# A change to a kernel

A Trainium2 kernel in raw Bass. Each change is traced through the code before it is run; then its result is given, and at the end why.

## The inputs

From the reference program:

~~~python
D_MODEL = 1024
BATCH = 1
SEQ = 256
DEPTH = 1
GRID_W = 64
CTX_LEN = 256
HEAD_DIM = 64
N_Q_HEADS = 8
N_KV_HEADS = 2
Q_PER_KV = N_Q_HEADS // N_KV_HEADS
ATTN_WIDTH = N_Q_HEADS * HEAD_DIM
KV_WIDTH = N_KV_HEADS * HEAD_DIM
WINDOW = 128
BLOCK = 128
ROPE_BASE = 10000.0
ROPE_PAIRS = HEAD_DIM // 4
CONV_WIDTH = D_MODEL // 2
CONV_K = 3
PEER_HEADS = 8
PEER_KEY_DIM = 256
PEER_N_KEYS = 128
PEER_N_EXPERTS = PEER_N_KEYS * PEER_N_KEYS
PEER_TOPK = 16
PEER_CHUNK = 128
N_MOD = 6
EPS = 1e-6
NEG_INF = -1e30
PROJ_SIZES = (ATTN_WIDTH, KV_WIDTH, KV_WIDTH, CONV_WIDTH, CONV_WIDTH, CONV_WIDTH, D_MODEL, D_MODEL)
PROJ_WIDTH = sum(PROJ_SIZES)
PROJ_SPLITS = tuple(int(s) for s in np.cumsum(PROJ_SIZES)[:-1])
KV_START = ATTN_WIDTH
KV_END = ATTN_WIDTH + 2 * KV_WIDTH
DEPTH_2 = 2
N_HEADS = 16
N_KV_HEADS_2 = 4
ROT_DIM = HEAD_DIM // 4
ROPE_THETA = 500000.0
MOBA_BLOCK = 256
MOBA_TOPK = 3
MOBA_QCHUNK = 32
D_FF = 2816
CONV_W = 3
N_A = DEPTH_2 // 2
N_B = DEPTH_2 - N_A
def setup_inputs(seed=0):
    out = dict(first_inputs(seed))
    for name, value in second_inputs(seed + 1).items():
        if name != "x":
            out[name + "_2"] = value
    return out
def setup_inputs(seed=0):
    import zlib
    import numpy as np
    out = dict(_drawn_inputs(seed))
    spreads = {}
    factors = {'attn_sink': 8.0,
     'attn_norm_2': 8.0,
     'kv_norm_2': 8.0,
     'sinks_b_2': 61.225,
     'ffn_norm_2': 4.712,
     'conv_b_2': 8.0,
     'final_norm_2': 8.316}
    for name, (base, spread) in spreads.items():
        noise = np.random.default_rng([zlib.crc32(name.encode()), seed]).standard_normal(out[name].shape)
        drawn = base * np.exp(spread * noise) if base else spread * noise
        out[name] = jnp.asarray(drawn.astype(out[name].dtype))
    for name, factor in factors.items():
        out[name] = (out[name] * factor).astype(out[name].dtype)
    return out
~~~

## The kernel

This version passes the check below. Parts that the changes do not touch are left out, as marked.

~~~python
from contextlib import ExitStack
import numpy as np
import concourse.bass as bass
from concourse import mybir
F32 = mybir.dt.float32
F32R = mybir.dt.float32r
U32 = mybir.dt.uint32
I32 = mybir.dt.int32
ALU = mybir.AluOpType
ACT = mybir.ActivationFunctionType
AX = mybir.AxisListType
P = 128
T = 256
TB = T // P
D = 1024
KT = D // P
HD = 64
EPS = 1e-6
NEG = -1e30
# ... lines 20 to 22 left out
CONV_TILES = 4
W_IN_CHUNKS = [2, 0, 1] + list(range(3, 17))
MOD_TILES = 6 * KT
# ... lines 26 to 28 left out
DOT_TILES = list(range(2 * KT, 3 * KT)) + list(range(4 * KT, 5 * KT)) + list(range(3 * KT, 4 * KT)) + list(range(5 * KT, 6 * KT))
DOTS_MIXED = 3 * KT
ROWS_1 = len(MODS_PE)
PEER_HEADS = 8
N_KEYS = 128
TOPK = 16
CHOSEN = PEER_HEADS * TOPK
# ... lines 36 to 38 left out
FF_TILES = D_FF // P
FF_STEPS = FF_TILES // 2
CONV_W = 3
LAYERS = 2
SLOTS = 3
CHUNK = 2048
WIDE = 256
ROWS = TB * CHOSEN
PAIR = 2 * D
RING = 8 + TB
DIAGS = 3
PAIRS = 8 * TOPK + 8
GROUPS = TB * PEER_HEADS
LEAD = 2
# ... lines 53 to 58 stand in the diff
C_FREQ = C_MEAN + P
C_EPS = C_FREQ + 1
# ... lines 61 to 71 left out
V_BMOD = 16
# ... lines 73 to 76 left out
V_KVN = V_CONV1 + CONV_W * CONV_TILES
V_FINAL2 = V_KVN + KT
V_ATTN = P
V_FFN = V_ATTN + LAYERS * KT
V_CONVB = V_FFN + LAYERS * KT
V_CONVW = 2 * P
V_END = V_CONVW + LAYERS * CONV_W * 2 * FF_TILES
def shape_constants():
# ... lines 85 to 110 left out
    low, up, strict = (np.where(v, 0.0, NEG) for v in (k <= q, k >= q, k > q))
# ... lines 112 to 115 left out
class Steps:
    def __init__(self, eng, sem):
        self.eng, self.sem, self.n = eng, sem, 0
        self.before = 0
    def mark(self, ins):
        ins.then_inc(self.sem, 1)
        self.n = self.n + 1
# ... lines 123 to 133 left out
def build(nc, a, out):
    ctx = ExitStack()
    with ctx:
        def sb(name, shape, dt=F32):
            return ctx.enter_context(nc.sbuf_tensor(name, shape, dt))
        def sem(name):
            return ctx.enter_context(nc.semaphore(name))
        const = sb("const", [P, C_END])
        vcol = sb("vcol", [P, V_END])
# ... lines 143 to 147 left out
        mod = sb("mod", [P, MOD_TILES, 2])
# ... lines 149 to 165 left out
        _, f_high, f_low = over(("before_f", [P, 44 * T], F32), ("f_high", [P, KT, T], F32R),
                                ("f_low", [P, KT, T], F32R))
        arena = sb("arena", [P, 64 * T])
        xT = sb("xT", [P, KT, T])
# ... lines 170 to 183 left out
        diag = sb("diag", [P, DIAGS, P])
# ... lines 185 to 204 left out
        banks = ctx.enter_context(nc.psum_tensor("banks", [P, 8, 512], F32))
        def region(tiles, at):
            return arena[:, at:at + tiles * T].rearrange("p (k t) -> p k t", k=tiles)
# ... lines 208 to 220 left out
        kdup2 = region(KV_HEADS_2, 36 * T)
# ... lines 222 to 224 left out
        ring = [arena[:, s * PAIR:(s + 1) * PAIR] for s in range(8)]
        ring += [t[:, :, :].rearrange("p b d -> p (b d)") for t in (tok_a, tok_b)]
        keysT = cT[:, :, :].rearrange("p k t -> p (k t)").rearrange("p (h n) -> p h n", n=P)
        mod_sum = spare[:, 0:len(MODS_DVE) * 2 * WIDE].rearrange("p (n s w) -> p n s w", n=len(MODS_DVE), s=2)
        dot_tiles = [region(4, 56 * T), region(4, 60 * T), hT[:, 0:4, :], hT[:, 4:8, :]]
        dot_tiles = [t.rearrange("p k t -> p (k t)") for t in dot_tiles]
# ... lines 231 to 237 stand in the diff
        peer_acc = hT[:, :, :].rearrange("p (b k) t -> p b (k t)", b=TB)
        ident = const[:, C_IDENT:C_IDENT + P]
# ... lines 240 to 256 left out
        tile_in, tile_used = [sem(f"tile_in{i}") for i in range(4)], sem("tile_used")
        gates_ready = sem("gates_ready")
        scaled, h_ready = sem("scaled"), sem("h_ready")
# ... lines 260 to 264 left out
        h_rounded, shifted, shifted_x = sem("h_rounded"), sem("shifted"), sem("shifted_x")
# ... lines 266 to 277 left out
        x_part = sem("x_part")
# ... lines 279 to 283 left out
        row_in = [sem(f"row_in{s}") for s in range(RING)]
        row_used = sem("row_used")
        dot_ready, gelu_ready, share_ready = sem("dot_ready"), sem("gelu_ready"), sem("share_ready")
        coef_ready, diag_ready = sem("coef_ready"), sem("diag_ready")
        acc_ready, acc_turned, acc_read = sem("acc_ready"), sem("acc_turned"), sem("acc_read")
# ... lines 289 to 292 left out
        gate_made, value_made = sem("gate_made"), sem("value_made")
# ... lines 294 to 300 stand in the diff
        row_root, row_inverse = sem("row_root"), sem("row_inverse")
# ... lines 302 to 372 left out
        def normed(norm, tiles=KT):
            return norm * KT // 2 + (tiles + 1) // 2
# ... lines 375 to 381 left out
        def add(src, used, kts=KT, split=True):
# ... lines 383 to 432 left out
        def ffn_split(l, kind, i, last=False):
            base = 2 * ffn_plan[l]["split"]
            if kind == "down":
                return base + 4 + 6 * i + (0 if last else 4)
            return base + (0 if kind == "gate" else 2) + (6 * i - 2 if not isinstance(i, int) or i > 0 else 0)
# ... lines 438 to 480 left out
                def ffn_down(i, slot=slots[2]):
                    rows = a["w_down_2"][bass.ds(i * P + l * FF_STEPS * P, P), :]
                    load(slot, rows, (down_made, i + (f0 + 1)))
# ... lines 484 to 498 left out
        def _(pe):
# ... lines 500 to 542 left out
            def norm_sum(src=hT):
                nonlocal norms
                for k in range(KT):
                    if k % 2 == 0:
                        pe.wait_ge(norm_squares, (norms * KT + k) // 2 + 1)
                    mm = nc.tensor.matmul(norm_bank(norms), averaging, src[:, k, :], start=(k == 0),
                                          stop=(k == KT - 1))
                mm.then_inc(norm_sums, 1)
                norms += 1
# ... lines 552 to 751 left out
            for i, c in enumerate(mix_chunks):
# ... lines 753 to 759 stand in the diff
                if h >= 2:
# ... lines 761 to 768 left out
            def turn_h2(g):
                if g >= 2:
                    pe.wait_ge(h2_read, g - 1)
                for j in range(4):
                    kt = 4 * (g % 2) + j
# ... lines 774 to 790 left out
            def turn_back(b):
                pe.wait_ge(acc_ready, 2 * (b + 1))
                if b > 0:
# ... lines 794 to 810 stand in the diff
                    if at == HALF_AT:
# ... lines 812 to 814 left out
                    if at == KEYS_AT:
# ... lines 816 to 822 stand in the diff
                def rotate():
# ... lines 824 to 833 left out
                for (kind, c), chunk in zip(proj2[l], proj2_chunks[l]):
                    norm = None
                    if l == 0 and (kind, c) == ("q", 0):
                        norm = 2
                    if l == 1:
                        norm = {("k", 0): 4, ("q", 0): 5}.get((kind, c))
# ... lines 840 to 871 left out
                slots, f0 = ffn_plan[l]["slots"], l * FF_STEPS
                def ffn_up(i, first=False):
                    for s, made, taken in ((0, gate_made, gate_taken), (1, value_made, value_taken)):
                        if not (first and l == 0):
                            pe.wait_ge(taken, i + f0)
                        for j in range(2):
                            pe.wait_ge(w_split, ffn_split(l, ("gate", "value")[s], i) + (j + 1))
                            wh, wl = (t[:, slots[s], :].rearrange("p (k n) -> p k n", k=KT)[:, :, j * P:(j + 1) * P]
                                      for t in (whigh, wlow))
                            for k in range(KT):
                                if first and s == 0 and j == 0 and k % 2 == 0:
                                    pe.wait_ge(h_ready, normed((3, 6)[l], k + 2))
# ... lines 884 to 890 left out
                def down_pair(i, kk, last):
                    pe.wait_ge(w_split, ffn_split(l, "down", i, last) + (kk + 1))
                    weights = (t[:, slots[0 if last else 2], :].rearrange("p (k n) -> p k n", k=2)[:, kk, :]
                               for t in (whigh, wlow))
                    return tuple(weights), tuple(t[:, bass.ds(i * 2 + kk, 1), :].rearrange("p a t -> p (a t)")
                                                 for t in (g_high, g_low))
                def ffn_down(i, first=False, last=False):
                    pe.wait_ge(ff_ready, i + (f0 + 1))
                    for kk in range(2):
                        (wh, wl), (gh, gl) = down_pair(i, kk, last)
                        for t in range(KT):
                            for n, (w, g) in enumerate(((wh, gh), (wh, gl), (wl, gh))):
                                mm = nc.tensor.matmul(banks[:, t // 2, (t % 2) * T:(t % 2 + 1) * T],
                                                      w[:, t * P:(t + 1) * P], g,
# ... lines 905 to 910 stand in the diff
                            nc.tensor.matmul(banks[:, 2 * b + k // 4, (k % 4) * P:(k % 4 + 1) * P],
                                             xT[:, k, b * P:(b + 1) * P], ident, start=(k % 4 == 0), stop=False,
                                             skip_group_check=True)
                def down_rows(i, b, kk, last):
                    (wh, wl), (gh, gl) = down_pair(i, kk, last)
                    for g, w in ((gh, wh), (gh, wl), (gl, wh)):
                        for half in range(2):
                            mm = nc.tensor.matmul(banks[:, 2 * b + half, :], g[:, b * P:(b + 1) * P],
                                                  w[:, half * 512:(half + 1) * 512], start=False,
                                                  stop=(last and kk == 1), skip_group_check=True)
                    return mm
                def ffn_down_rows(i, last=False):
                    pe.wait_ge(ff_ready, i + (f0 + 1))
# ... lines 924 to 932 left out
                    mm.then_inc(down_made, 1)
                ffn_up(0, True)
                ffn_up(1)
                if l == LAYERS - 1:
                    x_by_rows()
                    ffn_down_rows(0)
                    for i in range(2, FF_STEPS):
                        ffn_up(i)
                        ffn_down_rows(i - 1)
                    ffn_down_rows(FF_STEPS - 1, True)
                else:
                    ffn_down(0, True)
# ... lines 945 to 951 stand in the diff
            act.dma_start(const[:, 0:C_EARLY], a["const"][:, 0:C_EARLY]).then_inc(ident_in, 16)
            act.dma_start(vcol[:, P:], a["vectors"][:, P:V_END]).then_inc(more_in, 16)
            act.dma_start(sinks, a["vectors"][:, V_END:]).then_inc(more_in, 16)
            act.dma_start(posi, a["positions_2"]).then_inc(more_in, 16)
            def copy(dst, src):
                return nc.scalar.activation(dst, src, ACT.Copy)
            def flat(v):
                return v.rearrange("p k t -> p (k t)")
            def round_weights(slot, kts, landed_value):
                act.wait_ge(landed[slot], landed_value)
                if not isinstance(landed_value, int):
                    act.sem_inc(act_pass, 1)
                for src, dst in zip(half_views(slot, kts, wring), half_views(slot, kts, whigh)):
                    copy(dst, src).then_inc(w_rounded, 1)
# ... lines 966 to 971 left out
            def square(src, ready, count, step=1, dst=hT):
                nonlocal norms
                if norms >= 1:
                    act.wait_ge(norm_sums, norms)
                for g in range(4):
                    act.wait_ge(ready, count + (g + 1) * step)
                    nc.scalar.activation(dst[:, 2 * g:2 * g + 2, :], src[:, 2 * g:2 * g + 2, :],
                                         ACT.Square).then_inc(norm_squares, 1)
                norms += 1
            def sqrt(norm):
                act.wait_ge(norm_sums, norm + 1)
# ... lines 983 to 989 stand in the diff
                    act.wait_ge(x_part, part + g + 1)
                    for k in (2 * g, 2 * g + 1):
                        ins = nc.scalar.activation(high[:, k, :], xT[:, k, :], ACT.Copy, scale=gain[:, k:k + 1])
                    ins.then_inc(h_rounded, 1)
# ... lines 994 to 1002 left out
            nc.scalar.activation(csil[:, :, :].rearrange("p k s -> p s k"),
                                 vcol[:, V_C:V_C + 16].rearrange("p (s k) -> p s k", s=2), ACT.Silu).then_inc(cond_ready, 1)
# ... lines 1005 to 1017 left out
            def shift(dst, count, group, which, high=None):
                for k in range(KT):
                    act.wait_ge(scaled, count + k + 1)
                    ins = nc.scalar.activation(dst[:, k, :], dst[:, k, :], ACT.Identity,
                                               bias=mod[:, group * KT + k, which:which + 1])
                    ins.then_inc(shifted_x if high is not None else shifted, 1)
                    if high is not None and k % 2:
                        act.wait_ge(shifted_x, count + k + 1)
                        copy(high[:, k - 1:k + 1, :], dst[:, k - 1:k + 1, :]).then_inc(h_rounded, 1)
            def round_norm(count, src, high):
                for g in range(4):
                    act.wait_ge(scaled, count + 2 * g + 2)
                    copy(high[:, 2 * g:2 * g + 2, :], src[:, 2 * g:2 * g + 2, :]).then_inc(h_rounded, 1)
# ... lines 1031 to 1040 left out
            def exps(g):
                width = g["blocks"] * P
                act.wait_ge(max_ready, g["n"] + 1)
                for j, h in enumerate(g["heads"]):
                    part = scores[:, g["n"] % 2, j * width:(j + 1) * width]
# ... lines 1046 to 1058 left out
            def heads_out(plan, g):
# ... lines 1060 to 1064 left out
                copy(plan["high"][part], plan["o"][part]).then_inc(o_rounded, 1)
# ... lines 1066 to 1078 left out
            for slot in range(plan["slots"]):
                i, j = divmod(slot, 2)
                if j == 1 and i < 16:
# ... lines 1082 to 1086 left out
                    dst, part = dests[i]
                    act.wait_ge(proj_made, i + 1)
                    copy(flat(dst[:, 2 * part:2 * part + 2, :]), banks[:, i % 2, :]).then_inc(proj_read, 1)
# ... lines 1090 to 1118 left out
            for g in range(4):
                if g < 2:
                    round_next()
                if g >= 2:
                    for j in (2 * g - 4, 2 * g - 3):
                        act.wait_ge(merge_made, j + 1)
                        pair = slice(2 * j, 2 * j + 2)
# ... lines 1126 to 1132 stand in the diff
                act.wait_ge(ps_made, h + 1)
                copy(head_sc[:, :, h, :], banks[:, 4 + h % 2, :].rearrange("p (b n) -> p b n", b=TB)).then_inc(ps_read, 1)
# ... lines 1135 to 1149 left out
            def weights_of(g):
                act.wait_ge(best_shift, g + 1)
                part = share[:, g // PEER_HEADS, (g % PEER_HEADS) * TOPK:(g % PEER_HEADS + 1) * TOPK]
                nc.scalar.activation(part, part, ACT.Exp).then_inc(best_exp, 1)
            def spread(n):
# ... lines 1155 to 1162 left out
                if n >= DIAGS:
                    act.wait_ge(row_used, n - DIAGS + 1)
# ... lines 1165 to 1171 stand in the diff
            weights_of(0)
            weights_of(1)
            for n in range(ROWS):
# ... lines 1175 to 1181 left out
                if n % TOPK == TOPK - 1 and n // TOPK + LEAD < GROUPS:
# ... lines 1183 to 1194 stand in the diff
                    square(xT, x_part, 4)
                    norms += 1
                    for g in range(4):
                        for k in (2 * g, 2 * g + 1):
                            ins = nc.scalar.activation(cT[:, k, :], xT[:, k, :], ACT.Square,
                                                       scale=vcol[:, V_FINAL1 + k:V_FINAL1 + k + 1])
                        ins.then_inc(norm_squares, 1)
# ... lines 1202 to 1212 left out
                for n, (kind, c) in enumerate(proj2[l]):
# ... lines 1214 to 1217 left out
                    if kind == "v":
                        for b in range(TB):
                            ins = nc.scalar.activation(v2[:, b, c * WIDE:(c + 1) * WIDE],
                                                       banks[:, m % 3, b * WIDE:(b + 1) * WIDE], ACT.Copy,
                                                       scale=rcol[:, b:b + 1])
                        ins.then_inc(proj2_read, 1)
# ... lines 1224 to 1240 left out
                f0, fill, slots = l * FF_STEPS, ffn_plan[l]["fills"], ffn_plan[l]["slots"]
                bias0 = V_CONVB + l * 2 * FF_TILES
                tap0 = V_CONVW + (l * CONV_W + 2) * 2 * FF_TILES
                def begin(i, s, first):
                    taken, begun = ((gate_taken, gate_begun), (value_taken, value_begun))[s]
                    if not first:
                        act.wait_ge(ff_ready, i + f0)
                        act.sem_inc(act_pass, 1)
                    act.wait_ge(taken, i + (f0 + 1))
                    act.sem_inc(act_pass, 1)
                    for j in range(2):
                        t = i * 2 + (s * FF_TILES + j)
                        ins = nc.scalar.activation(cbuf[:, s, j, :], ubuf[:, s, j, :], ACT.Identity, bias=vcol[:, bass.ds(t + bias0, 1)],
                                                   scale=vcol[:, bass.ds(t + tap0, 1)])
# ... lines 1255 to 1261 stand in the diff
                    nc.scalar.activation(silu, tmp[:, 0, :], ACT.Silu).then_inc(silu_ready, 1)
                    if not last:
                        round_weights(slots[1], KT, (i + (fill[1] + 2)) * 16)
# ... lines 1265 to 1273 stand in the diff
                    ffn(i)
                ffn(FF_STEPS - 1, last=True)
# ... lines 1276 to 1278 left out
            for b in range(TB):
# ... lines 1280 to 1286 left out
                nc.scalar.activation(coef[:, 2 * b:2 * b + 1], coef[:, 2 * b:2 * b + 1], ACT.Identity,
                                     bias=const[:, C_EPS:C_EPS + 1], scale=1.0 / D).then_inc(row_mean, 1)
                act.wait_ge(row_mean, b + 1)
                nc.scalar.activation(rcol[:, b:b + 1], coef[:, 2 * b + 1:2 * b + 2], ACT.Sqrt,
                                     bias=coef[:, 2 * b:2 * b + 1], scale=1.0 / D).then_inc(row_root, 1)
# ... lines 1292 to 1296 left out
        def _(pool):
            for n, tile in enumerate(DOT_TILES):
                if n == 0:
                    pool.wait_ge(mod_rows, ROWS_1)
                if n == 2:
                    pool.wait_ge(h_ready, normed(1, 0))
                if n >= 4:
                    pool.wait_ge(tile_used, n - 3)
                pool.dma_start(dot_tiles[n % 4], a["w_mod_t"][(tile - 2 * KT) * P:(tile - 2 * KT + 1) * P, :]
                               ).then_inc(tile_in[n % 4], 16)
            for n in range(ROWS):
# ... lines 1308 to 1310 left out
                if n >= RING:
                    pool.wait_ge(row_used, n - RING + 1)
# ... lines 1313 to 1315 left out
                ).then_inc(row_in[n % RING], 16)
# ... lines 1317 to 1319 left out
        def _(dve):
# ... lines 1321 to 1324 left out
            def angles():
# ... lines 1326 to 1334 left out
                for part in (6.28125, 1.9340515136718750e-3, 1.2556659146e-6):
                    step.link(V.scalar_tensor_tensor(out=ang, in0=turns, scalar=-part, in1=ang, op0=ALU.mult, op1=ALU.add))
                step.link(V.tensor_scalar(ang, ang, 3.1415925, -3.1415925, ALU.min, ALU.max))
                step.link(V.tensor_scalar(turns, ang, -1.0, None, ALU.mult))
# ... lines 1339 to 1346 stand in the diff
                c = next(split_next, None)
                if c is not None:
                    low_weights(c["slot"], c["kts"], 2 * c["split"])
            def low_pair(dst, src, high):
                return V.tensor_tensor(dst, src, high.bitcast(F32), ALU.subtract)
# ... lines 1352 to 1354 left out
            def scale(dst, src, i, gain, ready, pairs=None, norm=None):
                def low(g):
                    dve.wait_ge(h_rounded, normed(norm, 2 * g + 2))
                    sl = slice(2 * g, 2 * g + 2)
                    low_pair(pairs[1][:, sl, :], dst[:, sl, :], pairs[0][:, sl, :]).then_inc(h_ready, 1)
                for k in range(KT):
                    V.scalar_tensor_tensor(out=dst[:, k, :], in0=src[:, k, :], scalar=gain[:, k:k + 1],
                                           in1=rstd[:, i % 2, :], op0=ALU.mult, op1=ALU.mult).then_inc(ready, 1)
                    if pairs is not None and k % 2 and k > 1:
# ... lines 1364 to 1376 stand in the diff
                                       banks[:, 7, 2 * first:2 * last].rearrange("p (t s) -> p t s", s=2), bias, ALU.add)
            def gains(n, group, which, norm):
                return V.scalar_tensor_tensor(out=gain1[:, n, :], in0=mod[:, group * KT:(group + 1) * KT, which],
                                              scalar=1.0, in1=vcol[:, norm:norm + KT], op0=ALU.add, op1=ALU.mult)
            def mod_by_rows(n):
                w = mod_early[MODS_DVE[n]]
                dve.wait_ge(mod_in[MODS_DVE[n]], 16)
                for k in range(KT):
                    step.settle()
                    for which in range(2):
                        total = mod_sum[:, n, which, :]
                        if k == 0:
                            ins = V.tensor_scalar(total, w[:, k, :], csil[:, k, which:which + 1], None, ALU.mult)
                        else:
                            ins = V.scalar_tensor_tensor(out=total, in0=w[:, k, :], scalar=csil[:, k, which:which + 1],
# ... lines 1392 to 1396 left out
                        else:
                            ins.then_inc(mod_added, 1)
# ... lines 1399 to 1421 left out
            def dot_tile():
                n = next(dot_next)
                w = dot_tiles[n % 4]
                dve.wait_ge(tile_in[n % 4], 16 * (n // 4 + 1))
                V.tensor_tensor_reduce(out=w, in0=w, in1=c_row, scale=1.0, scalar=0.0, op0=ALU.mult, op1=ALU.add,
                                       accum_out=mod[:, DOT_TILES[n], 0:1]).then_inc(tile_used, 1)
# ... lines 1428 to 1558 left out
            def attention(which):
                groups = plans[which]["groups"]
                def maxima(g):
# ... lines 1562 to 1574 left out
                    ins.then_inc(score_read, 1)
# ... lines 1576 to 1578 left out
                    low = by_parity(lowered[:, g["half"], g["qb"], lo:lo + heads])
# ... lines 1580 to 1583 left out
                    else:
                        V.tensor_scalar(low, most, -1.0, None, ALU.mult).then_inc(max_ready, 1)
                    if g["last"] and g["sink0"] is not None:
                        dve.wait_ge(max_ready, n + 1)
                        V.tensor_tensor(sinkexp[:, g["half"], g["qb"], :], lowered[:, g["half"], g["qb"], :],
                                        sinks[:, g["sink0"]:g["sink0"] + 8], ALU.subtract).then_inc(sink_shifted, 1)
# ... lines 1590 to 1603 left out
                def low_out(g):
                    part = (slice(None), slice(4 * g["half"], 4 * g["half"] + 4), slice(g["qb"] * P, (g["qb"] + 1) * P))
                    dve.wait_ge(o_rounded, g["finish"] + 1)
                    low_pair(a_low[part], plans[which]["o"][part], a_high[part]).then_inc(o_ready, 1)
# ... lines 1608 to 1617 left out
            dve.wait_ge(tile_used, DOTS_MIXED)
            mixed = mod[:, 2 * KT:5 * KT, 0]
            step.link(V.tensor_tensor(mixed, mixed, vcol[:, V_BMOD + 2 * KT:V_BMOD + 5 * KT], ALU.add))
            dve.sem_inc(mod_ready, 1)
            step.link(gains(2, 4, 0, V_N2))
            for g in range(8):
                dve.wait_ge(mix_made, g + 1)
                dve.wait_ge(gates_ready, g + 1)
                sl = slice(2 * (g % 4), 2 * (g % 4) + 2)
# ... lines 1627 to 1634 stand in the diff
                    V.tensor_tensor(tmp[:, g % 2, :], banks[:, g % 4, :], flat(sg_c[:, sl, :]),
                                    ALU.mult).then_inc(mix_read, 1)
# ... lines 1637 to 1643 left out
                            low_pair(flat(a_low[:, pair, :]), flat(merged[:, pair, :]),
                                     flat(a_high[:, pair, :])).then_inc(merge_ready, 1)
# ... lines 1646 to 1651 stand in the diff
                    ins = V.scalar_tensor_tensor(out=xT[:, k, :], in0=banks[:, g, j * T:(j + 1) * T],
                                                 scalar=mod[:, 2 * KT + k, 0:1], in1=xT[:, k, :], op0=ALU.mult,
                                                 op1=ALU.add)
# ... lines 1655 to 1663 stand in the diff
            three = [P, 8, TOPK]
            four = [P, 2, TOPK, TOPK]
# ... lines 1666 to 1697 left out
            def ranks(j):
                step.settle_apart()
                V.tensor_scalar(shares[:, bass.ds(j * TOPK, TOPK)], best[:, :], best[:, 0:1], None,
                                ALU.subtract).then_inc(best_shift, 1)
# ... lines 1702 to 1753 left out
            def normalise_shares(g):
# ... lines 1755 to 1758 left out
                V.tensor_scalar(part, part, gsum[:, 1, g:g + 1], None, ALU.mult).then_inc(share_ready, 1)
            def dot_product(n):
                b, k = divmod(n, CHOSEN)
                dve.wait_ge(row_in[n % RING], 16 * (n // RING + 1))
# ... lines 1763 to 1765 left out
            def turned_in(b):
                for g in range(2):
                    dve.wait_ge(acc_turned, 2 * b + g + 1)
                    for j in range(4):
# ... lines 1770 to 1774 left out
                        if b == TB - 1 and j % 2:
                            ins.then_inc(x_part, 1)
                if b < TB - 1:
                    ins.then_inc(acc_read, 1)
# ... lines 1779 to 1817 left out
            def x_out():
                dve.wait_ge(norm_squares, 20)
                for k in range(KT):
                    ins = V.scalar_tensor_tensor(out=xT[:, k, :], in0=xT[:, k, :],
                                                 scalar=vcol[:, V_FINAL1 + k:V_FINAL1 + k + 1], in1=rstd[:, 1, :],
                                                 op0=ALU.mult, op1=ALU.mult)
                ins.then_inc(x_scaled, 1)
# ... lines 1825 to 1827 left out
            for l in range(LAYERS):
                if l == 0:
# ... lines 1830 to 1836 stand in the diff
                    dve.sem_inc(scale_ready, 1)
                    table_scale(0)
                for n, (kind, c) in enumerate(proj2[l]):
                    if kind != "v":
                        dst = (q2 if kind == "q" else k2)[:, 2 * c:2 * c + 2, :]
# ... lines 1842 to 1844 left out
                        step.mark(V.tensor_tensor(dst, src, cosb2, ALU.mult))
# ... lines 1846 to 1848 left out
                        V.tensor_tensor(dst, dst, t, ALU.add).then_inc(roped2, 1)
                        r += 1
                    m += 1
                    if n < len(proj2[l]) - 1:
                        low_next()
                    if l == 0 and n == 2:
# ... lines 1855 to 1868 stand in the diff
                STEP = 4
                def take(i, s):
                    made, taken = ((gate_made, gate_taken), (value_made, value_taken))[s]
                    dve.wait_ge(made, i + (f0 + 1))
                    V.tensor_tensor(ubuf[:, s, :, :], banks[:, 4 + s, :].rearrange("p (j t) -> p j t", j=2), over_tiles,
                                    ALU.mult).then_inc(taken, 1)
                def taps(i, s, count):
                    begun, done = ((gate_begun, gate_done), (value_begun, value_done))[s]
                    dve.wait_ge(begun, i + (f0 + 1))
                    for back in (1, 2):
                        tap0 = V_CONVW + (l * CONV_W + 2 - back) * 2 * FF_TILES + s * FF_TILES
                        for j in range(2):
                            ins = V.scalar_tensor_tensor(
                                out=cbuf[:, s, j, back:T], in0=ubuf[:, s, j, 0:T - back],
                                scalar=vcol[:, bass.ds(i * 2 + (tap0 + j), 1)], in1=cbuf[:, s, j, back:T],
                                op0=ALU.mult, op1=ALU.add)
                            if back == 1:
                                ins.then_inc(dve_step, 1)
                        if back == 1:
                            dve.wait_ge(dve_step, count + (2 * s + 2))
                    ins.then_inc(done, 1)
# ... lines 1890 to 1899 stand in the diff
                    value = cbuf[:, 1, :, :].rearrange("p j t -> p (j t)")
# ... lines 1901 to 1910 stand in the diff
                ffn(FF_STEPS - 1, last=True)
                step.n += STEP * FF_STEPS
# ... lines 1913 to 1923 stand in the diff
                dve.wait_ge(x_rows_made, b + 1)
# ... lines 1925 to 1940 left out
    rows, at = [], 0
    for part, end in zip(order, [8, V_BMOD, V_N1, V_N2, V_FINAL1, V_CONV1, V_KVN, V_FINAL2, V_FINAL2 + KT, V_ATTN, V_FFN,
                                 V_CONVB, V_CONVB + LAYERS * 2 * FF_TILES, V_CONVW, V_END]):
        rows.append(np.zeros((end - at, P), np.float32) if part is None else part.reshape(end - at, P))
        at = end
# ... lines 1946 to 1985 left out
~~~

## The check

Each version is built for the chip and then run in the instruction-level simulator with its race detector on. The run must end, and the outputs must be finite and agree with the reference within bounds. A version can fail by a data race, a semaphore race, a deadlock, NaN or inf, wrong values, a read of memory that it has not written, or a refusal by the build. The simulator fills memory that was never written with NaN and refuses most reads of bytes that still belong to an earlier tile. The race detector takes semaphore waits and drains, with what follows from them, as order. Queue order serves between TensorE's matmuls and transposes, except in the row-tile case below; on another engine it does not order a compute instruction's write after an earlier compute instruction's read, whatever the distance. It also counts as data races, when nothing orders them, two engines on one PSUM bank and 32-partition quadrant, reads included; two matmuls from different row tiles of one tiling mode into one bank and quadrant; and two Pool instructions in which different Q7 cores both read or both write the same 16 partitions, the cores being counted from each operand's start partition. A wait on an engine's compute instruction covers its earlier compute instructions. Most reads of SBUF or PSUM bytes last written under another tensor's name are refused, padding included.

## Change 1, to the kernel above

~~~diff
--- before.py
+++ after.py
@@ -53,6 +53,7 @@
 EARLY_HEADS = LEAD + 1
 HALF_AT, OTHER_AT, KEYS_AT = 1, 5, 9
 TURN_ROW = CHOSEN + 7
+LAST_ROWS = ROWS - 6
 C_IDENT = 0
 C_ONES = C_IDENT + P
 C_MEAN = C_ONES + P
@@ -231,7 +232,7 @@
         z_high, z_low = c_high[:, 0:4, :], c_low[:, 0:4, :]
         o_high, o_low = c_high[:, 4:8, :], c_low[:, 4:8, :]
         mod_early = [arena[:, i * CHUNK:(i + 1) * CHUNK].rearrange("p (k n) -> p k n", k=KT) for i in range(MODS_EARLY)]
-        ctx_squares = region(KT, 0)
+        ctx_squares, x_squares = region(KT, 0), region(KT, 40 * T)
         kv_turned = arena[:, 32 * T:34 * T]
         h2tok = scores
         final_rows, row_squares = tok_b[:, 0, :], tok_b[:, 1, :]
@@ -294,7 +295,7 @@
         gate_begun, value_begun = sem("gate_begun"), sem("value_begun")
         gate_done, value_done = sem("gate_done"), sem("value_done")
         silu_ready, ff_ready = sem("silu_ready"), sem("ff_ready")
-        down_made = sem("down_made")
+        down_made, fall_made = sem("down_made"), sem("fall_made")
         final_rows_in, x_rows_made = sem("final_rows_in"), sem("x_rows_made")
         rows_squared, rows_gained = sem("rows_squared"), sem("rows_gained")
         row_mean = sem("row_mean")
@@ -753,7 +754,7 @@
                 mm = tile_pair(g % 4, c, high_low[0], (merge_ready, 0) if i == 0 else None)
                 mm.then_inc(mix_made, 1)
                 g += 1
-            norm_sum()
+            norm_sum(x_squares)
             pe.wait_ge(keys_in, 16)
             def key_scores(h):
                 pe.wait_ge(pq_read, h + 1)
@@ -794,17 +795,35 @@
                     pe.wait_ge(acc_read, b)
                 for g in range(2):
                     for j in range(4):
-                        kt = 4 * g + j
-                        mm = nc.tensor.transpose(banks[:, g, j * P:(j + 1) * P], peer_acc[:, b, kt * P:(kt + 1) * P],
-                                                 ident)
-                    mm.then_inc(acc_turned, 1)
+                        part = peer_acc[:, b, (4 * g + j) * P:(4 * g + j + 1) * P]
+                        if b == 0:
+                            mm = nc.tensor.transpose(banks[:, g, j * P:(j + 1) * P], part, ident)
+                        else:
+                            nc.tensor.matmul(banks[:, g, j * P:(j + 1) * P], part, ident, start=(j == 0), stop=False,
+                                             skip_group_check=True)
+                    if b == 0:
+                        mm.then_inc(acc_turned, 1)
+            def row_by_features(n):
+                for g in range(2):
+                    for j in range(4):
+                        at = D + (4 * g + j) * P
+                        mm = nc.tensor.matmul(banks[:, g, j * P:(j + 1) * P], ring[n % RING][:, at:at + P],
+                                              diag[:, n % DIAGS, :], start=False, stop=(n == ROWS - 1),
+                                              skip_group_check=True)
+                    if n == ROWS - 1:
+                        mm.then_inc(acc_turned, 1)
+                if n < ROWS - 1:
+                    mm.then_inc(row_used, 1)
             for n in range(ROWS):
                 b, k = divmod(n, CHOSEN)
                 pe.wait_ge(diag_ready, n + 1)
+                if n >= LAST_ROWS:
+                    row_by_features(n)
+                    continue
                 for half in range(2):
                     mm = nc.tensor.matmul(banks[:, 2 + 2 * b + half, :], diag[:, n % DIAGS, :],
                                           ring[n % RING][:, D + half * 512:D + (half + 1) * 512],
-                                          start=(k == 0), stop=(k == CHOSEN - 1))
+                                          start=(k == 0), stop=(k == CHOSEN - 1 or n == LAST_ROWS - 1))
                 mm.then_inc(row_used, 1)
                 h, at = n // TOPK + EARLY_HEADS, n % TOPK
                 if h < PEER_HEADS:
@@ -816,7 +835,8 @@
                         key_scores(h)
                 if n == TURN_ROW:
                     turn_back(0)
-            turn_back(1)
+                if n == LAST_ROWS - 1:
+                    turn_back(1)
             m = r = steps = 0
             for l in range(LAYERS):
                 pending = []
@@ -905,6 +925,17 @@
                                                       start=(first and t % 2 == 0 and kk == 0 and n == 0),
                                                       stop=(last and kk == 1 and n == 2), skip_group_check=True)
                     mm.then_inc(down_made, 1)
+                def ffn_down_banks(i):
+                    pe.wait_ge(ff_ready, i + (f0 + 1))
+                    halves = [down_pair(i, kk, True) for kk in range(2)]
+                    for t in range(KT):
+                        for kk, ((wh, wl), (gh, gl)) in enumerate(halves):
+                            for n, (w, g) in enumerate(((wh, gh), (wh, gl), (wl, gh))):
+                                mm = nc.tensor.matmul(banks[:, t // 2, (t % 2) * T:(t % 2 + 1) * T],
+                                                      w[:, t * P:(t + 1) * P], g, start=False,
+                                                      stop=(kk == 1 and n == 2), skip_group_check=True)
+                        if t % 2:
+                            mm.then_inc(fall_made, 1)
                 def x_by_rows():
                     for b in range(TB):
                         for k in range(KT):
@@ -945,7 +976,7 @@
                     with pe.Fori(2, FF_STEPS) as i:
                         ffn_up(i)
                         ffn_down(i - 1)
-                    ffn_down(FF_STEPS - 1, False, True)
+                    ffn_down_banks(FF_STEPS - 1)
         @block.scalar
         def _(act):
             act.dma_start(vcol[:, 0:P], a["vectors"][:, 0:P]).then_inc(vec_in, 16)
@@ -983,7 +1014,7 @@
                 nc.scalar.activation(root[:, norm % 2, :], norm_bank(norm), ACT.Sqrt,
                                      bias=const[:, C_EPS:C_EPS + 1]).then_inc(norm_root, 1)
             def square_x(norm):
-                square(xT, x_part, 0)
+                square(xT, x_part, 0, dst=x_squares)
                 sqrt(norm)
             def round_gained(part, gain, high):
                 for g in range(4):
@@ -1126,7 +1157,6 @@
                         copy(a_high[:, pair, :], merged[:, pair, :]).then_inc(merge_rounded, 1)
                     round_next()
             round_next()
-            act.wait_ge(tile_used, len(DOT_TILES))
             square_x(2)
             shift(hT, 2 * KT, 3, 0)
             def scores_out(h):
@@ -1165,7 +1195,7 @@
                 act.wait_ge(coef_ready, n + 1)
                 nc.scalar.activation(diag[:, n % DIAGS, :], ident, ACT.Copy, scale=c).then_inc(diag_ready, 1)
             def acc_out(b):
-                act.wait_ge(row_used, (b + 1) * CHOSEN)
+                act.wait_ge(row_used, (CHOSEN, LAST_ROWS)[b])
                 for half in range(2):
                     copy(peer_acc[:, b, half * 512:(half + 1) * 512], banks[:, 2 + 2 * b + half, :]
                          ).then_inc(acc_ready, 1)
@@ -1183,12 +1213,12 @@
                     weights_of(n // TOPK + LEAD)
                 if n == CHOSEN + 2:
                     acc_out(0)
+                if n == LAST_ROWS:
+                    acc_out(1)
             round_next()
-            acc_out(1)
             m = r = 0
             for l in range(LAYERS):
                 if l == 0:
-                    act.wait_ge(row_used, ROWS)
                     act.wait_ge(gain_ready, 1)
                     round_gained(4, gain2, a_high)
                     round_next()
@@ -1255,7 +1285,9 @@
                     ins.then_inc(begun, 1)
                 def ffn(i, first=False, last=False):
                     begin(i, 0, first)
-                    if not last:
+                    if last:
+                        round_weights(slots[0], 2, (fill[0] + FF_STEPS + 1) * 16)
+                    else:
                         round_weights(slots[0], KT, (i + (fill[0] + 2)) * 16)
                     begin(i, 1, first)
                     act.wait_ge(gate_done, i + (f0 + 1))
@@ -1265,9 +1297,7 @@
                     act.wait_ge(g_made, i + (f0 + 1))
                     act.sem_inc(act_pass, 1)
                     copy(g_high[:, bass.ds(i * 2, 2), :], cbuf[:, 1, :, :]).then_inc(g_rounded, 1)
-                    if last:
-                        round_weights(slots[0], 2, (fill[0] + FF_STEPS + 1) * 16)
-                    else:
+                    if not last:
                         round_weights(slots[2], 2, (i + (fill[2] + 1)) * 16)
                 ffn(0, first=(l == 0))
                 with act.Fori(1, FF_STEPS - 1) as i:
@@ -1339,8 +1369,10 @@
                 step.link(V.tensor_tensor(turns, turns, ang, ALU.max))
                 V.tensor_scalar(tmp[:, 0, T:2 * T], turns, -1.0, float(np.pi / 2), ALU.mult, ALU.add).then_inc(angles_ready, 1)
             split_next = iter(to_split)
-            def low_weights(slot, kts, count):
+            def low_weights(slot, kts, count, only=(0, 1)):
                 for j, (w, high, low) in enumerate(zip(*(half_views(slot, kts, t) for t in (wring, whigh, wlow)))):
+                    if j not in only:
+                        continue
                     dve.wait_ge(w_rounded, count + (j + 1))
                     V.tensor_tensor(low, w, high.bitcast(F32), ALU.subtract).then_inc(w_split, 1)
             def low_next():
@@ -1364,13 +1396,15 @@
                         low(k // 2 - 1)
                 if pairs is not None:
                     low(3)
+            def low_group(norm, gain, high, low, g):
+                dve.wait_ge(h_rounded, normed(norm, 2 * g + 2))
+                for k in (2 * g, 2 * g + 1):
+                    ins = V.scalar_tensor_tensor(out=low[:, k, :], in0=xT[:, k, :], scalar=gain[:, k:k + 1],
+                                                 in1=high[:, k, :].bitcast(F32), op0=ALU.mult, op1=ALU.subtract)
+                ins.then_inc(h_ready, 1)
             def low_gained(norm, gain, high, low):
                 for g in range(4):
-                    dve.wait_ge(h_rounded, normed(norm, 2 * g + 2))
-                    for k in (2 * g, 2 * g + 1):
-                        ins = V.scalar_tensor_tensor(out=low[:, k, :], in0=xT[:, k, :], scalar=gain[:, k:k + 1],
-                                                     in1=high[:, k, :].bitcast(F32), op0=ALU.mult, op1=ALU.subtract)
-                    ins.then_inc(h_ready, 1)
+                    low_group(norm, gain, high, low, g)
             def modulation(first, last):
                 bias = vcol[:, V_BMOD + first:V_BMOD + last].unsqueeze(2).to_broadcast([P, last - first, 2])
                 return V.tensor_tensor(mod[:, first:last, :],
@@ -1627,8 +1661,6 @@
                 if g < 4:
                     V.tensor_tensor(flat(merged[:, sl, :]), banks[:, g, :], flat(sg_a[:, sl, :]),
                                     ALU.mult).then_inc(mix_read, 1)
-                    dot_tile()
-                    dot_tile()
                     if g % 2:
                         low_next()
                 else:
@@ -1646,6 +1678,8 @@
                     if g in (6, 7):
                         low_next()
             for g in range(4):
+                dot_tile()
+                dot_tile()
                 dve.wait_ge(mix_made, 9 + g)
                 for j in range(2):
                     k = 2 * g + j
@@ -1655,9 +1689,9 @@
                 ins.then_inc(x_part, 1)
                 if g == 0:
                     low_next()
-                    dve.wait_ge(tile_used, len(DOT_TILES))
-                    gates = mod[:, 5 * KT:6 * KT, 0]
-                    step.mark(V.tensor_tensor(gates, gates, vcol[:, V_BMOD + 5 * KT:V_BMOD + 6 * KT], ALU.add))
+            dve.wait_ge(tile_used, len(DOT_TILES))
+            gates = mod[:, 5 * KT:6 * KT, 0]
+            step.mark(V.tensor_tensor(gates, gates, vcol[:, V_BMOD + 5 * KT:V_BMOD + 6 * KT], ALU.add))
             norm_inverse(2)
             dve.wait_ge(x_part, 4)
             scale(hT, xT, 2, gain1[:, 2, :], scaled)
@@ -1830,7 +1864,6 @@
                     both_norms()
                     table_scale(0)
                 else:
-                    low_gained(4, vcol[:, V_KVN:V_KVN + KT], f_high, f_low)
                     low_gained(5, vcol[:, V_ATTN + KT:V_ATTN + 2 * KT], a_high, a_low)
                     low_next()
                     norm_inverse(6)
@@ -1855,14 +1888,21 @@
                         x_out()
                 attention(1 + l)
                 dve.wait_ge(x_scaled, 1)
+                to_ffn = (3, 6)[l], vcol[:, V_FFN + l * KT:V_FFN + (l + 1) * KT], f_high, f_low
                 for g in range(4):
                     dve.wait_ge(wo_made, 4 * l + g + 1)
                     ins = V.tensor_tensor(flat(xT[:, 2 * g:2 * g + 2, :]), banks[:, g, :],
                                           flat(xT[:, 2 * g:2 * g + 2, :]), ALU.add)
                     ins.then_inc(x_part, 1)
-                    if g < 3:
+                    if g == 0:
                         low_next()
-                low_gained((3, 6)[l], vcol[:, V_FFN + l * KT:V_FFN + (l + 1) * KT], f_high, f_low)
+                    else:
+                        dve.wait_ge(x_part, 8 + 8 * l + g)
+                        low_group(*to_ffn, g - 1)
+                dve.wait_ge(x_part, 12 + 8 * l)
+                low_group(*to_ffn, 3)
+                low_next()
+                low_next()
                 norm_inverse(5 + 2 * l)
                 over_tiles = rstd[:, 1, :].unsqueeze(1).to_broadcast([P, 2, T])
                 f0, slots = l * FF_STEPS, ffn_plan[l]["slots"]
@@ -1890,10 +1930,12 @@
                 def ffn(i, last=False):
                     count = i * STEP + step.n
                     take(i, 0)
+                    if last:
+                        take(i, 1)
                     taps(i, 0, count)
                     if not last:
                         low_weights(slots[0], KT, ffn_split(l, "gate", i + 1))
-                    take(i, 1)
+                        take(i, 1)
                     taps(i, 1, count)
                     dve.wait_ge(value_done, i + (f0 + 1))
                     dve.wait_ge(silu_ready, i + (f0 + 1))
@@ -1901,10 +1943,12 @@
                     V.tensor_tensor(value, value, silu, ALU.mult).then_inc(g_made, 1)
                     if not last:
                         low_weights(slots[1], KT, ffn_split(l, "value", i + 1))
+                    if last:
+                        low_weights(slots[0], 2, ffn_split(l, "down", i, last), only=(0,))
                     dve.wait_ge(g_rounded, i + (f0 + 1))
                     low_pair(g_low[:, bass.ds(i * 2, 2), :], cbuf[:, 1, :, :],
                              g_high[:, bass.ds(i * 2, 2), :]).then_inc(ff_ready, 1)
-                    low_weights(slots[0 if last else 2], 2, ffn_split(l, "down", i, last))
+                    low_weights(slots[0 if last else 2], 2, ffn_split(l, "down", i, last), only=(1,) if last else (0, 1))
                 ffn(0)
                 with dve.Fori(1, FF_STEPS - 1) as i:
                     ffn(i)
@@ -1913,11 +1957,16 @@
                 low_next()
                 if l == LAYERS - 1:
                     break
-                dve.wait_ge(down_made, (l + 1) * FF_STEPS)
                 for g in range(4):
+                    dve.wait_ge(fall_made, g + 1)
                     ins = V.tensor_tensor(flat(xT[:, 2 * g:2 * g + 2, :]), banks[:, g, :],
                                           flat(xT[:, 2 * g:2 * g + 2, :]), ALU.add)
                     ins.then_inc(x_part, 1)
+                    if g > 0:
+                        dve.wait_ge(x_part, 12 + g)
+                        low_group(4, vcol[:, V_KVN:V_KVN + KT], f_high, f_low, g - 1)
+                dve.wait_ge(x_part, 16)
+                low_group(4, vcol[:, V_KVN:V_KVN + KT], f_high, f_low, 3)
                 low_next()
             dve.wait_ge(final_rows_in, 16)
             for b in range(TB):
~~~

### Trace

1. Hunks in order.
- Constants: LAST_ROWS = ROWS - 6 = 250, as ROWS = 2 × 128 = 256.
- x_squares = arena columns 40T..48T.
- New semaphore fall_made.
- PE norm_sum reads x_squares.
- PE turn_back(1) becomes identity matmuls into banks 0 and 1; rows 250..255 accumulate there through row_by_features; turn_back(1) moves to n = 249.
- PE ffn_down_banks replaces the last ffn_down of layer 0, over banks 0..3, incrementing fall_made.
- ACT: square_x writes x_squares; one tile_used wait goes; acc_out(1) moves to n = 250 with row_used 250; the row_used ROWS wait goes; the last down weights are rounded earlier.
- DVE: low_weights takes `only`; low_group is split out; eight dot tiles and the gates move; low groups move into the wo loop and the layer-0 fall; low_next moves; the last ffn is reordered.

2. Dot tiles. DOT_TILES has 32 entries. DOTS_MIXED is 24, so eight remain, and four trips of two in the new place issue the same eight. `dve.wait_ge(tile_used, len(DOT_TILES))` now follows the loop and precedes both the gates and `scale(hT, xT, 2, ...)`. Does ACT touch hT before the dot tiles in it are used? square_x now writes x_squares, and shift waits for `scaled`, which DVE raises after the tile_used wait. Closed. PE reads x_squares after norm_squares, and ACT wrote it under the arena name. What else occupied 40T..48T at that moment lies in omitted lines.

3. Turn of the second block. At n = 249 PE finishes banks 4 and 5 with stop and raises row_used to 250. turn_back(1) waits for acc_ready 4 and acc_read 1. ACT's acc_out(1), at trip 250, waits for row_used 250. Can ACT stall before PE has diag 250? The exact spread call is omitted. The old acc_out(1) directly after the loop needed all 256 rows, so the spreads are all inside the loop; one trip of lag still leaves spread(249) before the wait. No cycle is shown.

4. Arithmetic of that turn. The lhsT part is [token, feature] and rhs is ident, giving [feature, token]. Start at j = 0 clears the bits of the whole bank, and j = 1..3 overwrite where bits are clear, as the Trainium skill's PSUM page states. Rows 250..255 use start=False onto columns now written, so they add. The ring part times diag gives feature by token, scaled per token. acc_turned reaches 2 after block 0 and 3, 4 at n = 255, matching `2 * b + g + 1`. The arithmetic holds.

5. row_used now stops at 255. Printed waits: spread(255) needs 253, and Pool's gather 255 needs 246. The ROWS wait was removed. Does ACT then run ahead of PE? After acc_turned 3, DVE raises x_part to 6 and ACT may write a_high tiles 0..3 while PE's g = 1 matmuls still read ring[5], arena 46T..48T. Whether a_high overlaps that span is in omitted lines. This stays a possible race, not an established one.

6. Low groups by count. x_part is 8 on entering layer 0's wo loop. At g = 1 the wait is 9, group 0 done; at g = 3 it is 11; afterwards 12. The fall adds four: waits 13, 14, 15, 16. low_group waits for h_rounded 4·norm + g + 1, one per group of two ACT copies. All agree.

7. low_next in the wo loop: three calls before, now one at g = 0 and two after. Does wo_made 4 need one of the postponed splits? ffn_split puts gate 0 at base and value 0 at base + 2, and DVE's ffn(0) splits only gate 1 onward, so the last two calls are gate 0 and value 0. The first call is the only one a wo chunk could need, and it stays. Closed.

8. Last ffn step. ACT rounds the down weights after begin(0). DVE takes the value half before taps, so begin(1) finds value_taken. The half-splits with only=(0,) and (1,) wait for count + 1 and count + 2 and raise w_split in the same order. `down_pair` waits for each half. No cycle here.

9. Fall of layer 0. PE writes bank t // 2 and increments fall_made at t = 1, 3, 5, 7, so 1..4; DVE reads bank g after fall_made g + 1. For g = 0..2 PE's fall matmuls are then in a later bank, and for g = 3 they are done, so they share no bank with DVE's read.

10. What else hung on the removed increment? The old `ffn_down(FF_STEPS - 1, False, True)` ended with `mm.then_inc(down_made, 1)`. ffn_down_banks contains only `mm.then_inc(fall_made, 1)`. FF_STEPS is 22 // 2 = 11. Layer 0 now raises down_made for i = 0..9 only, ending at 10 instead of 11. The DVE wait for `(l + 1) * FF_STEPS` was removed with it.

11. Is down_made counted elsewhere? The weight loader has `load(slot, rows, (down_made, i + (f0 + 1)))`, with f0 taken as on PE, l * FF_STEPS; the diff does not touch it. The body of load is omitted, so both readings are tried. As a gate on the very load of step i it would need step i's own completion, impossible even in the passing code. So the pair names the moment step i has finished with its slot, and a later fill of that slot waits for it (or for one less, the step before).

12. By hand under that reading. The last layer-0 down chunk sits in slots[0], whose release is named by down_made 11. PE stands at 10. A refill of that slot for layer 1 waits for 11, which only layer 1's first ffn_down_rows can raise, and that comes after layer 1's projections and gate weights. Even if that refill used another signal, layer 1 has f0 = 11: step 0's release is 12, but ffn_down_rows(0) brings the count to 11. The next down chunk for slots[2] then waits for 12, which only ffn_down_rows(1) can raise, and that needs this chunk's w_split.

13. Can anything make up the missing one? The printed layer-1 path adds at most one per step, and no added line increments down_made. The loader stays one behind for ever, PE waits on w_split, DVE on w_rounded, ACT on landed.

14. Ranking. The unaltered loader count against a down_made one short stops the run on every schedule. The a_high and x_squares overlaps are only possible, and their layout is unseen. The forecast is a hang in the weight-load chain after layer 0's feed-forward.

Verdict before the run: it deadlocks (chance of passing: 10 in 100).

### Result

The version deadlocked.

~~~text
DeadlockException: Deadlock detected!
simulate(): machine quiescent with 10 timeline(s) still parked — deadlock:
  Core 0: SP waits for PE, PE waits for ACT, ACT waits for SP.
  The program has branches, so an instruction said to be still to come may never run.
  Core 0: SP is stuck at I-212 (DMACopy, kernel.py:446): down_made (Sem229) is 10 and must be >= 11. PE I-5677 (Matmult, kernel.py:949) would add 1, but comes 819 instructions after I-4751, where PE is stuck; 9 more instructions would add to it.
  Core 0: PE is stuck at I-4751 (EventSemaphore, just before kernel.py:851): proj2_read (Sem214) is 12 and must be >= 13. ACT I-9547 (Activation, kernel.py:988) would add 1, but comes 3 instructions after I-9543, where ACT is stuck; 5 more instructions would add to it.
  Core 0: ACT is stuck at I-9543 (Activation, kernel.py:988): landed1 (Sem108) is 448 and must be >= 464. SP I-212 (DMACopy, kernel.py:446) would add 16, but SP is stuck at it; 5 more instructions would add to it.
  Core 0: DVE is stuck at I-13542 (TensorTensor, kernel.py:1377): w_rounded (Sem154) is 152 and must be >= 153. ACT I-9543 (Activation, kernel.py:988) would add 1, but ACT is stuck at it; 33 more 
~~~

## Trying a fix

Steps 10 to 12 found it: SP I-212 sees `down_made` at 10 and needs 11, then ACT lacks `landed1` 464 and PE `proj2_read` 13. The repair must supply the eleventh count from the last matmul itself; `fall_made` 4 can give way, since DVE can wait for `down_made`.

~~~diff
--- before.py
+++ after.py
@@ -936,5 +936,5 @@
                                                       stop=(kk == 1 and n == 2), skip_group_check=True)
                         if t % 2:
-                            mm.then_inc(fall_made, 1)
+                            mm.then_inc(fall_made if t < KT - 1 else down_made, 1)
                 def x_by_rows():
                     for b in range(TB):
@@ -1959,5 +1959,8 @@
                     break
                 for g in range(4):
-                    dve.wait_ge(fall_made, g + 1)
+                    if g < 3:
+                        dve.wait_ge(fall_made, g + 1)
+                    else:
+                        dve.wait_ge(down_made, (l + 1) * FF_STEPS)
                     ins = V.tensor_tensor(flat(xT[:, 2 * g:2 * g + 2, :]), banks[:, g, :],
                                           flat(xT[:, 2 * g:2 * g + 2, :]), ALU.add)
~~~

The matmul at t = 7 now brings `down_made` to 11, after all reads of the last down weights, so the loader goes on and layer 1 reaches 21. DVE waits for `fall_made` 1 to 3 and then `down_made` 11, so bank 3 stays ordered. The risk left is a race that the deadlock hid, in code after the point where it stopped the run. Chance of passing: 80 in 100.

The patched version passed the check.

The pass confirms that the eleventh count frees the loader and that the check finds no further fault; the patched version was not run on a chip. The patch cures the fault and gives up no overlap of the change. "Must supply the eleventh count from the last matmul itself" is too strong: likely a PE wait for `fall_made` 4 followed by `sem_inc` on `down_made` would also do.

## Why change 1 failed

A wait for a count that no instruction able to run can supply never ends; this comes from the code and the message. The Trainium skill's page on debugging hangs lists unsatisfiable semaphore waits as a cause, so a chip would hang too (not run). Before the change, every `ffn_down` of layer 0 ended in `mm.then_inc(down_made, 1)`, which served the loader as well as DVE.

The trace in hindsight. The forecast was right. Step 10 decided it, and step 12's first reading, a refill that waits for layer 0's full count, is the wait in the message.

Step 13 is false in "PE waits on w_split": PE is stuck on `proj2_read`. Its ACT and DVE waits were right.

Steps 11 and 12 rested on the omitted body of `load`, step 7 on omitted wo chunks, and steps 2, 3 and 5 on omitted layout or spread calls. The patched version keeps step 2's `x_squares` and step 5's six late rows and passes, so the race detector found no race in either; that settles nothing about a chip.

To carry over. When an increment moves from one semaphore to another, look for every remaining wait on the old one, on the load queue too, and recount its final value.
